# A change to a kernel

A Trainium2 kernel in raw Bass. Each change is traced through the code before it is run; then its result is given, and at the end why.

## The inputs

From the reference program:

~~~python
D_MODEL = 1024
BATCH = 1
SEQ = 512
DEPTH = 2
PLE_DIM = 256
HEAD_DIM = 64
SB_WIDTH = D_MODEL // 4
SB_HEADS = SB_WIDTH // HEAD_DIM
MLA_WIDTH = D_MODEL // 2
MLA_HEADS = MLA_WIDTH // HEAD_DIM
MLA_NOPE_DIM = 64
MLA_ROPE_DIM = 32
MLA_V_DIM = HEAD_DIM
MLA_Q_RANK = 384
MLA_KV_RANK = 256
CONV_WIDTH = D_MODEL // 4
CONV_K = 3
MIX_WIDTH = SB_WIDTH + MLA_WIDTH + CONV_WIDTH
IN_SIZES = (SB_WIDTH, SB_WIDTH, SB_WIDTH,
            MLA_Q_RANK, MLA_KV_RANK, MLA_ROPE_DIM,
            CONV_WIDTH, CONV_WIDTH, CONV_WIDTH)
IN_WIDTH = sum(IN_SIZES)
D_FF = 2816
Q_BLOCK = 128
ROPE_BASE = 10000.0
EPS = 1e-6
NEG_INF = -1e30
DEPTH_2 = 1
POOL_WINDOWS = (2, 4, 8, 16)
POOL_GROUPS = len(POOL_WINDOWS)
POOL_WIDTH = D_MODEL // 2
POOL_GROUP_DIM = POOL_WIDTH // POOL_GROUPS
RNN_WIDTH = D_MODEL
RNN_HEADS = 16
RNN_HEAD_DIM = RNN_WIDTH // RNN_HEADS
RNN_CONV = 4
LRU_C = 8.0
D_FF_2 = 3 * D_MODEL
FFN_CONV = 3
N_BRANCH = 2
RMS_EPS = 1e-6
IN_POOL = POOL_WIDTH
def setup_inputs(seed=0):
    out = dict(first_inputs(seed))
    for name, value in second_inputs(seed + 1).items():
        if name != "x":
            out[name + "_2"] = value
    return out
def setup_inputs(seed=0):
    import zlib
    import numpy as np
    out = dict(_drawn_inputs(seed))
    spreads = {}
    factors = {'g_mla_q': 7.43,
     'g_mla_kv': 4.621,
     'g_ffn2_post': 2.736,
     'g_ple_pre': 3.691,
     'g_mix_post_2': 2.882,
     'pool_scale_2': 3.359,
     'b_rg_gates_2': 50.554,
     'g_ffn_post_2': 3.14,
     'ffn_conv_b_2': 8.0,
     'g_ple_gate_2': 8.0,
     'g_ple_post_2': 6.029,
     'conv_b_2': 3.296}
    for name, (base, spread) in spreads.items():
        noise = np.random.default_rng([zlib.crc32(name.encode()), seed]).standard_normal(out[name].shape)
        drawn = base * np.exp(spread * noise) if base else spread * noise
        out[name] = __import__('jax').numpy.asarray(drawn.astype(out[name].dtype))
    for name, factor in factors.items():
        out[name] = (out[name] * factor).astype(out[name].dtype)
    return out
~~~

## The kernel

This version passes the check below. Parts that the changes do not touch are left out, as marked.

~~~python
from contextlib import ExitStack
import numpy as np
import concourse.bass as bass
from concourse import mybir
F32 = mybir.dt.float32
F32R = mybir.dt.float32r
BF16 = mybir.dt.bfloat16
I32 = mybir.dt.int32
ACT = mybir.ActivationFunctionType
ALU = mybir.AluOpType
AXX = mybir.AxisListType.X
P = 128
T = 512
TC = T // P
D = 1024
DC = D // P
LAYERS = 2
FF = 2816
FF2 = 3072
EPS = 1e-6
NRAW = 2
FIRST = 8
NSPLIT = 4
UNIT = 1024
# ... lines 25 to 27 left out
ROPE = 32
QK = HD + ROPE
# ... lines 30 to 32 left out
POOL_WINDOWS = (2, 4, 8, 16)
NEG_INF = -1e30
ROPE_BASE = 10000.0
# ... lines 36 to 41 stand in the diff
    def done(self, *events):
        self.count += self.step
        for event in events:
            assert self.table.get(event, self.count) == self.count, event
            self.table[event] = self.count
        return self.handle, self.step
    def at(self, *event):
        return self.handle, self.table[event] if self.counted else 1
# ... lines 50 to 68 left out
def layer_of(s):
    return s // 4
class Weights:
    def __init__(self, a):
        self.a, self.units, self.place = a, [], {}
# ... lines 74 to 82 left out
    def add(self, key, *parts):
        self.place[key] = len(self.units)
        self.units.append(parts)
    def rows(self, name, layer, first, k, col, width):
        source = self.a[name][layer, first:first + k * P, col:col + width]
        return source.rearrange("(k p) n -> p k n", p=P), (k, width)
    def heads(self, name, layer, first, width, lo, hi):
        source = self.a[name][layer, first:first + P, :].rearrange("p (h c) -> p h c", c=width)
        return source[:, :, lo:hi], (MLA_HEADS, hi - lo)
    def ffn(self, s):
        l = layer_of(s) if s < 8 else 0
        gate, up, down, width, shift = (
# ... lines 95 to 100 stand in the diff
        for k in range(width // P):
            self.add((s, "down", k), self.rows(down, l, k * P, 1, 0, D))
    def mix(self, s):
        l = layer_of(s)
        for no, (col, width) in enumerate(((512, 512), (1024, 512), (1440, 512), (1952, 256), (0, 512))):
# ... lines 106 to 136 left out
    def first(self, s):
# ... lines 138 to 145 left out
    def tiles(self):
        own = {u: NSPLIT + i for s in range(len(STAGES)) for i, u in enumerate(self.held(s))}
        own.update({u: 2 * NSPLIT + i for s in (4, 8) for i, u in enumerate(self.first(s)[:2])})
        tile, before, last, ring = [], [], {}, 0
        for u in range(len(self.units)):
            t = own.get(u, ring % NSPLIT)
            ring += u not in own
            tile.append(t)
# ... lines 154 to 166 stand in the diff
            assert cursor[0] <= nc.sbuf_usable_end, (cursor[0], nc.sbuf_usable_end)
            return start
        def at(name, shape, dt, offset):
            return nc.alloc_sbuf_tensor_at(name, shape, dt, offset=int(offset))
        def sb(name, shape, dt=F32):
            size = 4
            for n in shape[1:]:
                size *= n
            return at(name, shape, dt, take(size))
        X = sb("X", [P, DC, T])
        halves_at = cursor[0]
        HH = sb("HH", [P, DC, T], F32R)
        HL = sb("HL", [P, DC, T], F32R)
        hid_at = take(96 * KB)
        raw = [sb(f"raw{i}", [P, UNIT]) for i in range(NRAW)]
        WH = [sb(f"WH{i}", [P, UNIT], F32R) for i in range(NSPLIT)]
        WL = [sb(f"WL{i}", [P, UNIT], F32R) for i in range(NSPLIT)]
        R = sb("R", [P, T])
        RP = sb("RP", [P, T])
        g_at = cursor[0]
        G = [sb(f"G{i}", [P, T]) for i in range(2)]
        U = [sb(f"U{i}", [P, T]) for i in range(2)]
# ... lines 189 to 195 left out
        first_gains = sb("first_gains", [P, DC])
        eps = sb("eps", [P, 1])
        tiny = sb("tiny", [P, 1])
        first_means = sb("first_means", [P, 16])
# ... lines 200 to 205 stand in the diff
        ntri = consts[:, 3 * P:4 * P]
        mask01 = consts[:, 4 * P:5 * P]
# ... lines 208 to 213 left out
        sinT = at("sinT", [P, T], F32, rope_at + 2 * KB)
        def hid_tile(name, shape, kb, dt=F32):
# ... lines 216 to 223 stand in the diff
        QM = hid_tile("QM", [P, MLA_HEADS, T], 12)
        KM = hid_tile("KM", [P, MLA_HEADS, T], 28)
# ... lines 226 to 243 left out
        PTOK = hid_tile("PTOK", [P, 2, T], 44)
# ... lines 245 to 249 left out
        SQC = hid_tile("SQC", [P, 4, HALF], 44)
        E = hid_tile("E", [P, DC, T], 28)
        SQY = [hid_tile(f"SQY{i}", [P, HALF], 24 + i) for i in range(2)]
# ... lines 253 to 256 left out
        TOTAL_Y = [U[0][:, h * HALF:(h + 1) * HALF] for h in range(2)]
# ... lines 258 to 274 left out
        pw = at("pw", [P, TC, P], F32, rope_at)
        lam = at("lam", [P, 3, 8], F32, rope_at + 2 * KB)
# ... lines 277 to 283 stand in the diff
        act = sem("s_scalar")
        vec = sem("s_vector")
        pool = sem("s_gpsimd")
        params_in = sem("s_params", 16)
        gains_in = sem("s_first_gains", 16)
        consts_in = sem("s_consts", 16)
        first_gate_in = [sem(f"s_first_gate{i}", 16) for i in range(5)]
        x_in = [sem(f"s_x_chunk{i}", 16) for i in range(DC)]
        x_second_in = sem("s_x_second_halves", 16)
        pos_in = sem("s_positions", 16)
        tokens_in = sem("s_tokens", 16)
        rope_in = sem("s_rope", 16)
        small_in = sem("s_small", 16)
# ... lines 297 to 302 stand in the diff
        first_row = 0
        for name, k in layer_rows:
# ... lines 305 to 307 left out
        for part in second_rows:
# ... lines 309 to 316 left out
        def pre_gain(s, n):
            if s == 0:
                return first_gains[:, n:n + 1]
            if s > 7:
                return gain(("g_mix_pre", "g_ffn_pre", "g_ple_gate")[s - 8], s, n)
            return gain(("g_ffn1_pre", "g_mix_pre", "g_ffn2_pre", "g_ple_pre")[s % 4], s, n)
# ... lines 323 to 330 left out
        def part(h):
            return slice(h * HALF, (h + 1) * HALF)
# ... lines 333 to 343 left out
        y_place = {q: i for i, q in enumerate(y_order)}
        def y_at(s, h, n):
# ... lines 346 to 352 stand in the diff
                e.wait_ge(*pe.at("unit", W[s, "down", (11, 5, 9, 13)[tile_of[u] - NSPLIT]]))
            elif s is not None and STAGES[s] == "mix":
                e.wait_ge(*pe.at("unit", W[s, "out", 0]))
            elif u in first_units[4] + first_units[8] and tile_of[u] >= 2 * NSPLIT:
                e.wait_ge(*pe.at("unit", W[3 if u in first_units[4] else 7, "proj", 1]))
            elif before_in_tile[u] is not None:
# ... lines 359 to 365 stand in the diff
            n = W.size(u)
            e.wait_ge(*high.at(u))
            e.tensor_tensor(WL[tile_of[u]][:, 0:n], raw[raw_of(u)][:, 0:n], WH[tile_of[u]][:, 0:n].bitcast(F32),
                            ALU.subtract).then_inc(*low.done((u,)))
# ... lines 370 to 374 left out
        MIX_AHEAD = {s: [W[s, "in", no, kp] for no in range(1, 5) for kp in range(4)] +
# ... lines 376 to 379 left out
        STEPS = MLA_HEADS // 2 * TC
# ... lines 381 to 388 left out
        def value_bank(t):
            return (2, 3, 6, 7)[t]
# ... lines 391 to 409 stand in the diff
            if u == 0:
                for j in range(2):
                    e.dma_start(tile[:, j:j + 1, :], source[:, j:j + 1, :]).then_inc(*first_gate_in[j].done((0, j)))
                    e.dma_start(X[:, j, part(0)], a["x"][j][:, part(0)]).then_inc(*x_in[j].done(("x", 0, j)))
                e.dma_start(X[:, 0:2, part(1)], a["x"][0:2, :, part(1)].rearrange("c p t -> p c t")).then_inc(
                    *x_second_in.done(("x", 1)))
            else:
                e.dma_start(tile, source).then_inc(*first_gate_in[u + 1].done((u,)))
                for n in (2 * u, 2 * u + 1):
                    e.dma_start(X[:, n, :], a["x"][n]).then_inc(*x_in[n].done(("x", n)))
        def sync_between(e, u):
            if u == 4:
# ... lines 422 to 428 stand in the diff
                    e.wait_ge(*vec.at("k_rope", s))
                    e.wait_ge(*vec.at("v_turned", s, 1))
                    e.dma_start(KM[rows32, :, :], KR[rows32, :].unsqueeze(1).to_broadcast([ROPE, MLA_HEADS, T])
# ... lines 432 to 464 left out
        def trio(e, o, wh, wl, ah, al, start, stop, skip=False):
            e.matmul(o, wh, ah, start=start, stop=False, skip_group_check=skip)
            e.matmul(o, wl, ah, start=False, stop=False, skip_group_check=skip)
            return e.matmul(o, wh, al, start=False, stop=stop, skip_group_check=skip)
        def high_of(u):
            return WH[tile_of[u]]
        def low_of(u):
            return WL[tile_of[u]]
# ... lines 473 to 516 left out
        def tensor_group(e, s, name, units, cols, banks, free, after={}, early=None):
# ... lines 518 to 540 left out
            def chunk(u, i, j, columns):
                kc, c = 2 * u + j, cols(i, j)
                return trio(e, ps[i][:, columns], high_of(u)[:, c], low_of(u)[:, c], HH[:, kc, columns],
                            HL[:, kc, columns], kc == 0 and i in (1, 3), kc == DC - 1)
# ... lines 545 to 565 left out
        def tensor_first_group(e, s, name, cols, free):
            units = first_units[s]
# ... lines 568 to 591 left out
        def group_banks(g):
            return range(4) if g % 2 == 0 else range(4, DC)
        def second_free(s):
            if STAGES[s] == "ple":
                return [[act.at("y_scale", s, 1)], [vec.at("gated", s, 1, 5)], [vec.at("gated", s, 1, 6)]]
            return [[act.at("y_scale", s, 1)], [y_at(s, 1, 5)], [y_at(s, 1, 6)]]
# ... lines 598 to 601 left out
        def tensor_first_rows(e, units, operand, ready, free, banks=range(DC)):
# ... lines 603 to 631 left out
        def tensor_last_rows(e, s, units, operand, ready, free, banks=range(DC)):
# ... lines 633 to 635 left out
            for h in range(2):
                order = ([(k, b) for k in held for b in range(4)] + [(k, b) for b in range(4, DC) for k in held]
                         if h == 0 else [(k, b) for b in range(DC) for k in held])
                for k, b in order:
                    u = units[k]
                    if h == 0 and b == 0:
                        e.wait_ge(*low.at(u))
                        for wait in ready(k):
                            e.wait_ge(*wait)
# ... lines 645 to 650 left out
                    events = ([("y", s, h, b)] if k == nk - 1 else []) + ([("unit", u)] if h and b == DC - 1 else [])
                    if events:
                        last.then_inc(*pe.done(*events))
                    if h and b == 2 and k == nk - 1:
# ... lines 655 to 660 stand in the diff
                first = (i % 2) * 512 + j * 256 + (i // 2) * P
                return slice(first, first + P)
# ... lines 663 to 676 stand in the diff
            return PTH2 if s == LAST else PTH
        def token_low(s):
            return PTL2 if s == LAST else PTL
        def tensor_embeddings(e, s, c, first_bank, free):
            u = W[s, "proj", c]
            e.wait_ge(*low.at(u))
            e.wait_ge(*vec.at("tokens_low", s))
            for i in range(4):
                b = first_bank + i
                for wait in free[i]:
                    e.wait_ge(*wait)
# ... lines 688 to 701 left out
            tensor_group(e, s, "gate", [W[s, "gate", 0, kp] for kp in range(4)], wide, range(4),
                         [[act.at("embedding", s, b)] for b in range(4)], {(3, 1, 0): both_squares})
        def tensor_ple(e, s):
            tensor_first_gates(e, s)
            units = [W[s, "gate", 1, kp] for kp in range(4)]
            def products(h, i, kp, squares=False):
# ... lines 708 to 731 left out
        def tensor_last(e, s):
            tensor_first_gates(e, s)
            units = [W[s, "gate", 1, kp] for kp in range(4)]
            for i in range(4):
                b = 4 + i
                e.wait_ge(*{6: act.at("embedding_scale"), 7: act.at("x_scale", s)}.get(b, act.at("embedding", s, b)))
                for h, columns in enumerate(LAST_COLUMNS if i == 3 else (slice(0, T),)):
                    if h:
                        e.wait_ge(*vec.at("gated", s, 3))
                    target = ps[3 if h else b][:, columns]
# ... lines 742 to 756 left out
        def tensor_mix(e, s):
# ... lines 758 to 761 left out
            def keys_rope():
                e.wait_ge(*vec.at("rope_weights", s, DC - 1))
                e.wait_ge(*act.at("x_scale", s))
                for kc in range(DC):
                    rows = slice(kc % 4 * ROPE, kc % 4 * ROPE + ROPE)
# ... lines 767 to 987 left out
        def tensor_mix2(e, s):
# ... lines 989 to 1023 left out
            units = [W[s, "pool_out", k] for k in range(4)]
# ... lines 1025 to 1038 left out
                        [[vec.at("pool_gated", s, b)] for b in range(DC)])
            tensor_last_rows(e, s, [W[s, "o", k] for k in range(8)],
                        lambda k: (HH[:, k, :], HL[:, k, :]), lambda k: [vec.at("merged_low", s, k)],
# ... lines 1042 to 1049 stand in the diff
            e.wait_ge(*pe.at("x_squares", s))
            inverse_root(e, R[:], ps[7][:], D, "x_scale", s)
        def scalar_x_sum_high(e, s):
            e.wait_ge(*vec.at("x_sum", s))
# ... lines 1054 to 1060 stand in the diff
                target = SQC[:, n - 4, :]
            elif n:
                i = y_place[s, h, n]
                target = SQY[i % 2][:]
                if STAGES[s] == "ple" and n < 6:
                    e.wait_ge(*vec.at("y_sum", s, 1, 3))
                elif i >= 2:
                    e.wait_ge(*vec.at("y_sum", *y_order[i - 2]))
            e.activation(target, source, ACT.Square).then_inc(*act.done(("y_square", s, h, n)))
        def scalar_products(e, s, h, n):
            e.wait_ge(*pe.at("y", s, h, n))
            scalar_y_square(e, s, h, n, ps[n][:, part(h)])
            e.activation(Y[:, n, part(h)], ps[n][:, part(h)], ACT.Copy, scale=post_gain(s, n)).then_inc(*act.done(
# ... lines 1074 to 1170 left out
        def scalar_first_high(e, u, c, *event):
            e.activation(WH[tile_of[u]][:, c], raw[raw_of(u)][:, c], ACT.Copy).then_inc(*high.done(event))
        def scalar_first_input(e, n, columns, *halves):
            e.activation(HH[:, n, columns], X[:, n, columns], ACT.Copy, scale=pre_gain(0, n)).then_inc(*act.done(
                *[("h_high", 0, h, n) for h in halves]))
        def scalar_masks(e):
            e.wait_ge(*consts_in.at("consts"))
            e.wait_ge(*pe.at("warm"))
            for i, c0 in enumerate((0, 5 * P, 6 * P)):
                e.activation(masks[:, i, :], consts[:, c0:c0 + P], ACT.Copy).then_inc(*act.done(("masks", i)))
            e.wait_ge(*act.at("masks", 2))
            e.activation(round_ones[:], ones, ACT.Copy).then_inc(*act.done(("round_ones",)))
        def scalar_tables(e):
# ... lines 1184 to 1190 stand in the diff
                ahead = ([W[s, "gu", g + 1, kp] for kp in range(4)] if g < n_groups - 1 else
                         [W[s, "down", k] for k in range(4)])
                if g == 1 and s in (2, 6):
                    scalar_tokens(e, s + 1, PTOK)
# ... lines 1195 to 1219 left out
        def scalar_tokens(e, s, tokens):
            e.wait_ge(*tokens_in.at("tokens", s))
            if s == LAST:
                e.wait_ge(*pe.at("unit", W[s - 1, "down", 15]))
            e.activation(token_high(s)[:], tokens[:], ACT.Copy).then_inc(*act.done(("tokens_high", s)))
# ... lines 1225 to 1227 left out
        def scalar_ple(e, s):
            units = first_units[s + 1]
# ... lines 1230 to 1293 left out
        def scalar_mix(e, s):
            ahead = list(MIX_AHEAD[s])
# ... lines 1296 to 1583 left out
        def vector_tables(e):
            e.wait_ge(*pos_in.at("positions"))
            e.tensor_copy(ang[:], posi[:]).then_inc(*vec.done(("angle", 0)))
            e.wait_ge(*consts_in.at("consts"))
            e.wait_ge(*vec.at("angle", 0))
            e.tensor_scalar(ang[:], ang[:], inv, None, ALU.mult).then_inc(*vec.done(("angle",)))
            for name, t, quarter in (("sin", sinT, 0.0), ("cos", cosT, 0.25)):
                e.wait_ge(*(vec.at("angle") if name == "sin" else vec.at("sin")))
                e.tensor_scalar(turns[:], ang[:], 1.0 / TWO_PI, quarter, ALU.mult, ALU.add).then_inc(*vec.done((name, 0)))
                e.wait_ge(*vec.at(name, 0))
                e.tensor_scalar(turns[:], turns[:], MAGIC, MAGIC, ALU.add, ALU.subtract).then_inc(*vec.done((name, 1)))
                e.wait_ge(*vec.at(name, 1))
                stt(e, t[:], turns[:], -C1, ang[:], ALU.mult, ALU.add).then_inc(*vec.done((name, 2)))
                for i, c in enumerate((-C2, -C3)):
                    e.wait_ge(*vec.at(name, 2 + i))
                    stt(e, t[:], turns[:], c, t[:], ALU.mult, ALU.add).then_inc(*vec.done((name, 3 + i)))
                e.wait_ge(*vec.at(name, 4))
                e.tensor_scalar(t[:], t[:], quarter * TWO_PI, 3.1415925, ALU.add, ALU.min).then_inc(*vec.done((name, 5)))
                e.wait_ge(*vec.at(name, 5))
                e.tensor_scalar(t[:], t[:], -3.1415925, None, ALU.max).then_inc(*vec.done((name,)))
# ... lines 1604 to 1610 left out
        def vector_x_sum(e, s, h, m):
# ... lines 1612 to 1617 left out
            if m == 3 and h == 1:
                for half in range(2):
                    e.wait_ge(*vec.at("x_pairs", s, half, 3))
                e.tensor_tensor(TZ[:, :, part(0)], TZ[:, :, part(0)], TZ[:, :, part(1)], ALU.add).then_inc(*vec.done(
                    ("x_sum", s)))
        def vector_x_sum_low(e, s):
            e.wait_ge(*act.at("x_sum_high", s))
            e.tensor_tensor(two(XSL), TZ[:, :, part(0)], two(XSH).bitcast(F32), ALU.subtract).then_inc(*vec.done(
                ("x_sum_low", s)))
# ... lines 1627 to 1635 stand in the diff
            if STAGES[s] == "ple":
                for n in (2 * m, 2 * m + 1):
                    e.wait_ge(*vec.at("y", s, h, n))
                    y = Y[:, n, part(h)]
# ... lines 1640 to 1661 left out
        def vector_end(e, s):
# ... lines 1663 to 1705 left out
        def vector_tokens(e, s, tokens):
            e.wait_ge(*act.at("tokens_high", s))
            e.tensor_tensor(token_low(s)[:], tokens[:], token_high(s)[:].bitcast(F32), ALU.subtract).then_inc(*vec.done(
# ... lines 1709 to 1715 stand in the diff
                ahead = ([W[s, "gu", g + 1, kp] for kp in range(4)] if g < n_groups - 1 else
                         [W[s, "down", k] for k in range(4)])
# ... lines 1718 to 1723 left out
                if g == 0:
                    e.wait_ge(*act.at("x_scale", s))
# ... lines 1726 to 1756 left out
        def vector_conv_columns(e, s, g):
            taps = par[:, cs["ffn_conv_w_2"]:cs["ffn_conv_w_2"] + 72].rearrange("p (k c) -> p k c", k=3)
            bias = cs["ffn_conv_b_2"] + 2 * g
# ... lines 1760 to 1777 left out
        def vector_ple(e, s):
            units = first_units[s + 1]
# ... lines 1780 to 2329 left out
        def gpsimd_mix2(e, s):
            for g in range(4):
                width = POOL_WINDOWS[g]
# ... lines 2333 to 2336 left out
                while step < width:
                    dst = U[side]
# ... lines 2339 to 2356 left out
        def _(e):
            sync_program(e)
        @block.scalar
        def _(e):
            scalar_program(e)
        @block.vector
        def _(e):
            vector_program(e)
        @block.gpsimd
        def _(e):
            gpsimd_program(e)
        @block.tensor
        def _(e):
# ... lines 2370 to 2401 left out
def layout(inputs):
# ... lines 2403 to 2408 left out
    rows = [v[name][l].reshape(k, P) for l in range(LAYERS) for name, k in layer]
# ... lines 2410 to 2412 left out
    v["params"] = np.ascontiguousarray(np.concatenate(rows).T)
    v["constants"] = constant_table()
    return v
# ... lines 2416 to 2422 stand in the diff
        aps[name] = nc.dram_tensor(f"in_{name}", v.shape, mybir.dt.from_np(v.dtype), kind="ExternalInput").ap()
    out = nc.dram_tensor("out_x", (DC, P, T), F32, kind="ExternalOutput").ap()
# ... lines 2425 to 2427 left out
~~~

## The check

Each version is built for the chip and then run in the instruction-level simulator with its race detector on. The run must end, and the outputs must be finite and agree with the reference within bounds. A version can fail by a data race, a semaphore race, a deadlock, NaN or inf, wrong values, a read of memory that it has not written, or a refusal by the build. The simulator fills memory that was never written with NaN and refuses most reads of bytes that still belong to an earlier tile. The race detector takes semaphore waits and drains, with what follows from them, as order. Queue order serves between TensorE's matmuls and transposes, except in the row-tile case below; on another engine it does not order a compute instruction's write after an earlier compute instruction's read, whatever the distance. It also counts as data races, when nothing orders them, two engines on one PSUM bank and 32-partition quadrant, reads included; two matmuls from different row tiles of one tiling mode into one bank and quadrant; and two Pool instructions in which different Q7 cores both read or both write the same 16 partitions, the cores being counted from each operand's start partition. A wait on an engine's compute instruction covers its earlier compute instructions. Most reads of SBUF or PSUM bytes last written under another tensor's name are refused, padding included.

## Change 1, to the kernel above

~~~diff
--- before.py
+++ after.py
@@ -36,6 +36,13 @@
 CONSTS = 8 * P + 1 + 16 + 64
 KB = 1024
 HALF = T // 2
+SEVEN = (0, 2, 4, 6)
+SEVEN_GROUPS = range(2, 10)
+PHASES = 7
+EXTRA = 4
+QUARTERS = ((0, 0), (0, 1), (1, 1), (1, 0))
+SPLIT_OF = ((0, 0), (0, 0), (0, 0), (1, 0), (0, 1), (1, 1), (0, 0))
+FREED = ((0, 1), (1, 1), (1, 0), (0, 0))
 class Signal:
     def __init__(self, handle, step=1):
         self.handle, self.step, self.count, self.table, self.counted = handle, step, 0, {}, False
@@ -95,6 +102,10 @@
             ("w_up_2", "w_up_2", "w_down_2", FF2, FF2) if s > 8 else
             ("w1_gate", "w1_up", "w1_down", FF, 0) if s % 4 == 0 else ("w2_gate", "w2_up", "w2_down", FF, 0))
         for g in range(width // 256):
+            if s in SEVEN and g in SEVEN_GROUPS:
+                for ph in range(PHASES):
+                    self.add((s, "seven", g, ph))
+                continue
             for kp in range(4):
                 self.add((s, "gu", g, kp), self.rows(gate, l, kp * 256, 2, g * 256, 256),
                          self.rows(up, l, kp * 256, 2, g * 256 + shift, 256))
@@ -154,13 +165,51 @@
             before.append(last.get(t))
             last[t] = u
         return tile, before
+    def quarter(self, s, g, q):
+        parts = []
+        for name in (("w1_gate", "w1_up") if s % 4 == 0 else ("w2_gate", "w2_up")):
+            rows = self.a[name][layer_of(s), :, g * 256 + q[1] * P:g * 256 + (q[1] + 1) * P]
+            parts.append((rows.rearrange("(k j p) n -> p k j n", j=2, p=P)[:, :, q[0], :], (4, P)))
+        return parts
+    def loads(self):
+        names = {u: key for key, u in self.place.items()}
+        order, slot_of, held_by, turn, queue = [], {}, {}, 0, []
+        def load(key, parts, slot, stage=None):
+            order.append((key, parts, slot, held_by.get(slot), stage))
+            slot_of[key], held_by[slot] = slot, key
+        for u, parts in enumerate(self.units):
+            name = names[u]
+            s = name[0]
+            if name[1] == "seven":
+                if name[3]:
+                    continue
+                first = name[2] == SEVEN_GROUPS[0]
+                if first:
+                    queue = [NRAW + FIRST + EXTRA - 1, turn, 1 - turn, *range(NRAW + FIRST, NRAW + FIRST + EXTRA - 1)]
+                    untouched = set(queue[3:])
+                for q in QUARTERS:
+                    slot = queue.pop(0)
+                    load((s, name[2], q), self.quarter(s, name[2], q), slot, s if slot in untouched else None)
+                    untouched.discard(slot)
+                queue += [slot_of[s, name[2], q] for q in FREED]
+            elif s in SEVEN and name[1] == "gu" and name[2] > SEVEN_GROUPS[-1]:
+                slot = queue.pop(0)
+                load(u, parts, slot)
+                queue.append(slot)
+                turn = min(range(NRAW), key=queue.index)
+            elif u < FIRST:
+                load(u, parts, NRAW + u)
+            else:
+                load(u, parts, turn)
+                turn = 1 - turn
+        return order, slot_of
     def size(self, u):
-        return sum(shape[0] * shape[1] for _, shape in self.units[u])
+        return sum(shape[0] * shape[1] for _, shape in self.units[u]) or UNIT
 def build_program(nc, a, out):
     with ExitStack() as ctx:
         def sem(name, step=1):
             return Signal(ctx.enter_context(nc.semaphore(name)), step)
-        cursor = [16 * KB + 128]
+        cursor = [KB + 128]
         def take(size):
             start = cursor[0]
             cursor[0] += (size + 31) // 32 * 32
@@ -200,6 +249,11 @@
         stats = sb("stats", [P, 12])
         masks = sb("masks", [P, 3, P], BF16)
         fw_cols = sb("fw_cols", [P, 4, 2])
+        spare_raw = sb("spare_raw", [P, UNIT])
+        P1C = sb("P1C", [P, 2, HALF])
+        Q5C = sb("Q5C", [P, 2, HALF])
+        VE = sb("VE", [P, T])
+        C = at("C", [P, 2, 2, 2, HALF], F32, g_at)
         ident = consts[:, 0:P]
         ones = consts[:, P:2 * P]
         nones = consts[:, 2 * P:3 * P]
@@ -216,8 +270,16 @@
             return at(name, shape, dt, hid_at + kb * KB)
         HIDH = hid_tile("HIDH", [P, 24, T], 0, F32R)
         HIDL = hid_tile("HIDL", [P, 24, T], 48, F32R)
+        HIDF = hid_tile("HIDF", [P, 22, T], 0)
+        HIDL_LOW = hid_tile("HIDL_LOW", [P, 22, T], 0, F32R)
+        HIDH_HIGH = hid_tile("HIDH_HIGH", [P, 22, T], 48, F32R)
+        HF = hid_tile("HF", [P, DC, T], 8)
+        SH = hid_tile("SH", [P, 4, 4, HALF], 48, F32R)
+        SF = hid_tile("SF", [P, 4, 4, HALF], 64)
+        SL = hid_tile("SL", [P, 4, 4, HALF], 64, F32R)
         Y = hid_tile("Y", [P, DC, T], 0)
         raw += [hid_tile(f"first_raw{i}", [P, UNIT], 28 + 4 * i) for i in range(FIRST)]
+        raw += [hid_tile(f"extra_raw{i}", [P, UNIT], 80 + 4 * i) for i in range(EXTRA - 1)] + [spare_raw]
         QS = hid_tile("QS", [P, 2, T], 0)
         KS = hid_tile("KS", [P, 2, T], 4)
         VS = hid_tile("VS", [P, TC, 256], 8)
@@ -277,7 +339,7 @@
         CG = [at(f"CG{j}", [P, T], F32, rope_at + 2 * KB * j) for j in range(2)]
         banks = ctx.enter_context(nc.psum_tensor("banks", [P, DC, T], F32))
         ps = [banks[:, i, :] for i in range(DC)]
-        landed = [sem(f"s_weights_landed{i}", 16) for i in range(NRAW + FIRST)]
+        landed = [sem(f"s_weights_landed{i}", 16) for i in range(NRAW + FIRST + EXTRA)]
         high = sem("s_weights_high")
         low = sem("s_weights_low")
         pe = sem("s_tensor")
@@ -297,6 +359,8 @@
         stored = sem("s_stored", 16)
         W = Weights(a)
         tile_of, before_in_tile = W.tiles()
+        loads, slot_of = W.loads()
+        product_of = {W[s, "seven", g, ph]: (s, g, ph) for s in SEVEN for g in SEVEN_GROUPS for ph in range(PHASES)}
         first_units = [W.first(s) for s in range(len(STAGES))]
         layer_rows, second_rows = param_rows()
         cp, cs, widths = {}, {}, []
@@ -346,7 +410,23 @@
             return (vec if STAGES[s] == "ple" else act).at("y", s, h, n)
         held_units = [W.held(s) for s in range(len(STAGES))]
         def raw_of(u):
-            return NRAW + u if u < FIRST else u % NRAW
+            if u in product_of:
+                s, g, ph = product_of[u]
+                return slot_of[s, g, SPLIT_OF[ph]]
+            return slot_of[u]
+        def raw_quarter(s, g, q):
+            return raw[slot_of[s, g, q]]
+        def quarter_landed(s, g, q):
+            return landed[slot_of[s, g, q]].at((s, g, q))
+        def slot_free(key):
+            if isinstance(key, int):
+                return low.at(key)
+            s, g, q = key
+            if q == (1, 0):
+                return vec.at("weight_sum", s, g, 6)
+            return low.at(W[s, "seven", g, {(0, 1): 4, (1, 1): 5, (0, 0): 6}[q]])
+        def third(bank):
+            return ps[bank][:].rearrange("p (u c) -> p u c", u=2)
         def tiles_free(e, u):
             s = next((s for s in range(len(STAGES)) if u in held_units[s]), None)
             if s is not None and STAGES[s] == "ffn":
@@ -359,7 +439,11 @@
                 e.wait_ge(*pe.at("unit", before_in_tile[u]))
         def split_high(e, u):
             n = W.size(u)
-            e.wait_ge(*landed[raw_of(u)].at(u))
+            if u not in product_of:
+                e.wait_ge(*landed[raw_of(u)].at(u))
+            else:
+                s, g, ph = product_of[u]
+                e.wait_ge(*(quarter_landed(s, g, SPLIT_OF[ph]) if ph in (0, 3, 5) else vec.at("weight_sum", s, g, ph)))
             tiles_free(e, u)
             e.activation(WH[tile_of[u]][:, 0:n], raw[raw_of(u)][:, 0:n], ACT.Copy).then_inc(*high.done((u,)))
         def split_low(e, u):
@@ -391,19 +475,21 @@
         def sb_weights(p):
             return SW if p else SW_FIRST[:, :, 2:2 + TC, :]
         def sync_program(e):
-            for u, parts in enumerate(W.units):
-                sync_between(e, u)
-                if u >= FIRST + NRAW:
-                    e.wait_ge(*low.at(u - NRAW))
-                start = 0
+            for key, parts, slot, earlier, stage in loads:
+                sync_between(e, key)
+                if stage is not None:
+                    e.wait_ge(*pe.at("gate_up0", stage, 3))
+                elif earlier is not None:
+                    e.wait_ge(*slot_free(earlier))
+                start, size = 0, sum(shape[0] * shape[1] for _, shape in parts)
                 for source, (k, width) in parts:
-                    tile = raw[raw_of(u)][:, start:start + k * width]
+                    tile = raw[slot][:, start:start + k * width]
                     tile = tile.rearrange("p (k n) -> p k n", k=k)
-                    if u in first_units[0] and start == 0:
-                        sync_first_gate(e, u, tile, source)
+                    if key in first_units[0] and start == 0:
+                        sync_first_gate(e, key, tile, source)
                     else:
-                        e.dma_start(tile, source).then_inc(*landed[raw_of(u)].done(
-                            (u,) if start + k * width == W.size(u) else (u, start)))
+                        e.dma_start(tile, source).then_inc(*landed[slot].done(
+                            (key,) if start + k * width == size else (key, start)))
                     start += k * width
             sync_store(e)
         def sync_first_gate(e, u, tile, source):
@@ -422,7 +508,7 @@
                 e.dma_start(par[:], a["params"]).then_inc(*params_in.done(("params",)))
                 e.dma_start(consts[:], a["constants"]).then_inc(*consts_in.done(("consts",)))
             if u == W[0, "down", 6]:
-                e.wait_ge(*vec.at("hidden_low", 0, FF // P - 1))
+                e.wait_ge(*vec.at("hidden", 0, FF // P - 1))
                 e.dma_start(posi[:], a["positions"].to_broadcast([P, T])).then_inc(*pos_in.done(("positions",)))
             for s in (1, 5):
                 if u == W[s, "key"]:
@@ -655,6 +741,36 @@
                         tensor_first_squares(e, s)
         def wide(i, j):
             return slice(j * 512 + i * P, j * 512 + i * P + P)
+        def group_free(s, g):
+            if s in SEVEN and g in SEVEN_GROUPS:
+                return [[act.at("c21", s, g)], [vec.at("c11", s, g)], [vec.at("c12", s, g)],
+                        [vec.at("evacuated", s, g % 2, 3)]]
+            return [[vec.at("evacuated", s, g, i)] for i in range(4)]
+        def tensor_seven(e, s, g):
+            x, y, z = group_banks(g)[:3]
+            x_free, y_free, z_free, _ = group_free(s, g - 2)
+            def chunk(j, t):
+                return lambda kp: (HH[:, 2 * kp + j, part(t)], HL[:, 2 * kp + j, part(t)])
+            def summed(i):
+                return lambda kp: (SH[:, i, kp, :], SL[:, i, kp, :])
+            products = ((x, True, chunk(0, 0), x_free),
+                        (z, True, summed(0), [*z_free, vec.at("input_low", s, 0)]),
+                        (x, False, summed(1), [act.at("p1", s, g), vec.at("input_low", s, 1)]),
+                        (y, True, chunk(1, 0), y_free),
+                        (x, False, summed(2), [act.at("u2", s, g), vec.at("input_low", s, 2)]),
+                        (z, False, summed(3), [act.at("q5", s, g), vec.at("input_low", s, 3)]),
+                        (x, False, chunk(1, 1), [act.at("u3", s, g)]))
+            for ph, (bank, opens, operand, waits) in enumerate(products):
+                u = W[s, "seven", g, ph]
+                e.wait_ge(*low.at(u))
+                for wait in waits:
+                    e.wait_ge(*wait)
+                for up in range(2):
+                    for kp in range(4):
+                        c = slice(up * T + kp * P, up * T + (kp + 1) * P)
+                        last = trio(e, ps[bank][:, part(up)], high_of(u)[:, c], low_of(u)[:, c], *operand(kp),
+                                    opens and up == kp == 0, kp == 3, not (opens and up == 0))
+                last.then_inc(*pe.done(("seven", s, g, ph), ("unit", u)))
         def tensor_ffn(e, s):
             n_groups = groups(s)
             def cols(i, j):
@@ -663,14 +779,21 @@
             tensor_first_group(e, s, "gate_up0", cols, rows_free(s - 1) if s else [[]] * 4)
             for g in range(1, n_groups):
                 if g > 1:
-                    free = [[vec.at("evacuated", s, g - 2, i)] for i in range(4)]
+                    free = group_free(s, g - 2)
                 else:
-                    free = second_free(s - 1) + [[act.at("x_scale", s)]] if s else [[], [], [], [act.at("x_scale", s)]]
+                    free = (second_free(s - 1) if s else [[], [], []]) + [[act.at("x_scale", s)]]
+                    if s in SEVEN:
+                        free[3].append(vec.at("variance", s))
+                if s in SEVEN and g in SEVEN_GROUPS:
+                    tensor_seven(e, s, g)
+                    continue
                 tensor_group(e, s, f"gate_up{g}", [W[s, "gu", g, kp] for kp in range(4)], cols, group_banks(g), free,
                              early=(lambda: tensor_x_squares(e, s)) if g == 1 else None)
             tensor_last_rows(e, s, [W[s, "down", k] for k in range(2 * n_groups)],
-                             lambda k: (HIDH[:, k, :], HIDL[:, k, :]), lambda k: [vec.at("hidden_low", s, k)],
-                             [[vec.at("evacuated", s, n_groups - (1 if b in group_banks(n_groups - 1) else 2), b % 4)]
+                             lambda k: ((HIDH_HIGH if s in SEVEN else HIDH)[:, k, :],
+                                        (HIDL_LOW if s in SEVEN else HIDL)[:, k, :]),
+                             lambda k: [vec.at("hidden_low", s, k)],
+                             [group_free(s, n_groups - (1 if b in group_banks(n_groups - 1) else 2))[b % 4]
                               for b in range(DC)],
                              [*group_banks(n_groups), *group_banks(n_groups - 1)])
         def token_high(s):
@@ -1042,8 +1165,11 @@
                         [[vec.at("lru_gated", s, b)] for b in range(DC)])
         def ln_exp_table(e):
             e.preload_act_table_set("natural_log_exp_and_others")
-        def inverse_root(e, dst, source, width, *event):
-            e.activation(dst, source, ACT.Ln, bias=eps[:, 0:1], scale=1.0 / width).then_inc(*act.done((*event, "ln")))
+        def inverse_root(e, dst, source, width, *event, floor=True):
+            if floor:
+                e.activation(dst, source, ACT.Ln, bias=eps[:, 0:1], scale=1.0 / width).then_inc(*act.done((*event, "ln")))
+            else:
+                e.activation(dst, source, ACT.Ln, scale=1.0 / width).then_inc(*act.done((*event, "ln")))
             e.wait_ge(*act.at(*event, "ln"))
             e.activation(dst, dst, ACT.Exp, scale=-0.5).then_inc(*act.done(event))
         def scalar_x_scale(e, s):
@@ -1054,7 +1180,7 @@
             e.activation(two(XSH), TZ[:, :, part(0)], ACT.Copy).then_inc(*act.done(("x_sum_high", s)))
         def scalar_y_scale(e, s, h, bank):
             e.wait_ge(*pe.at("y_squares", s, h))
-            inverse_root(e, RP[:, part(h)], ps[bank][:, part(0)], D, "y_scale", s, h)
+            inverse_root(e, RP[:, part(h)], ps[bank][:, part(0)], D, "y_scale", s, h, floor=s not in SEVEN)
         def scalar_y_square(e, s, h, n, source):
             target = TOTAL_Y[h]
             if STAGES[s] == "ple" and h and n > 3:
@@ -1184,7 +1310,102 @@
             for name, table in (("sin", sinT), ("cos", cosT)):
                 e.wait_ge(*vec.at(name))
                 e.activation(table[:], table[:], ACT.Sin).then_inc(*act.done((name,)))
+        def after_seven(s, g, i):
+            return W[s, "seven", g + 1, i] if g < SEVEN_GROUPS[-1] else W[s, "gu", g + 1, i]
+        def scalar_sums(e, s):
+            e.wait_ge(*vec.at("x", s, 1, 3) if s else vec.at("h_low", 0, 1, 7))
+            for n in range(DC):
+                e.activation(HF[:, n, :], X[:, n, :], ACT.Copy, scale=pre_gain(s, n)).then_inc(*act.done(
+                    ("h_full", s, n)))
+        def scalar_sum_high(e, s, i):
+            e.wait_ge(*vec.at("input_sum", s, i))
+            if s == 0 and i == 0:
+                e.wait_ge(*low.at(FIRST - 1))
+            e.activation(SH[:, i, :, :], SF[:, i, :, :], ACT.Copy).then_inc(*act.done(("input_high", s, i)))
+        def scalar_copy(e, s, g, name, ph, bank, target, *waits):
+            e.wait_ge(*pe.at("seven", s, g, ph))
+            for wait in waits:
+                e.wait_ge(*wait)
+            e.activation(target, third(bank), ACT.Copy).then_inc(*act.done((name, s, g)))
+        def scalar_silu(e, s, g, j):
+            e.wait_ge(*vec.at("evacuated", s, g, 2 * j))
+            e.activation(G[j][:], G[j][:], ACT.Silu).then_inc(*act.done(("gate", s, g, j)))
+        def scalar_silu_half(e, s, g, t):
+            e.wait_ge(*vec.at("gate_scaled", s, g, t))
+            e.activation(C[:, 0, t, :, :], C[:, 0, t, :, :], ACT.Silu).then_inc(*act.done(("gate_half", s, g, t)))
+        def scalar_hidden_high(e, s, k):
+            e.wait_ge(*vec.at("hidden", s, k))
+            if k == 0:
+                e.wait_ge(*pe.at("seven", s, SEVEN_GROUPS[-1], 5))
+            if k == 16:
+                e.wait_ge(*low.at(W[s, "gu", SEVEN_GROUPS[-1] + 1, 3]))
+            e.activation(HIDH_HIGH[:, k, :], HIDF[:, k, :], ACT.Copy).then_inc(*act.done(("hidden_high", s, k)))
+        def scalar_c21(e, s, g):
+            scalar_copy(e, s, g, "c21", 6, group_banks(g)[0], C[:, :, 1, 0, :])
+        def scalar_seven(e, s):
+            ahead = [W[s, "gu", 1, kp] for kp in range(4)]
+            last = SEVEN_GROUPS[-1]
+            split_high(e, ahead[0])
+            scalar_x_sum_high(e, s)
+            split_high(e, ahead[1])
+            scalar_sums(e, s)
+            scalar_x_scale(e, s)
+            split_high(e, ahead[2])
+            split_high(e, ahead[3])
+            if s in (2, 6):
+                scalar_tokens(e, s + 1, PTOK)
+            scalar_silu(e, s, 0, 0)
+            scalar_silu(e, s, 0, 1)
+            scalar_sum_high(e, s, 0)
+            scalar_sum_high(e, s, 1)
+            for i in range(3):
+                split_high(e, after_seven(s, 1, i))
+                if i < 2:
+                    scalar_sum_high(e, s, 2 + i)
+            for g in SEVEN_GROUPS:
+                x, y, z = group_banks(g)[:3]
+                first = g == SEVEN_GROUPS[0]
+                if not first:
+                    scalar_c21(e, s, g - 1)
+                split_high(e, W[s, "seven", g, 3])
+                if first:
+                    scalar_silu(e, s, 1, 0)
+                    scalar_silu(e, s, 1, 1)
+                else:
+                    scalar_silu_half(e, s, g - 1, 1)
+                scalar_copy(e, s, g, "p1", 0, x, P1C[:], *([] if first else [vec.at("c11", s, g - 1)]))
+                split_high(e, W[s, "seven", g, 4])
+                scalar_copy(e, s, g, "q5", 1, z, Q5C[:], *([] if first else [vec.at("c22", s, g - 1)]))
+                split_high(e, W[s, "seven", g, 5])
+                scalar_copy(e, s, g, "u2", 2, x, C[:, :, 0, 1, :],
+                            vec.at("hidden", s, 3) if first else vec.at("hidden_half", s, g - 1, 0))
+                split_high(e, W[s, "seven", g, 6])
+                split_high(e, after_seven(s, g, 0))
+                scalar_copy(e, s, g, "u3", 4, x, C[:, :, 1, 1, :],
+                            vec.at("hidden", s, 3) if first else vec.at("hidden_half", s, g - 1, 1))
+                split_high(e, after_seven(s, g, 1))
+                split_high(e, after_seven(s, g, 2))
+                scalar_silu_half(e, s, g, 0)
+            scalar_c21(e, s, last)
+            split_high(e, W[s, "gu", last + 1, 3])
+            scalar_silu_half(e, s, last, 1)
+            for k in range(4):
+                for i in range(3):
+                    scalar_hidden_high(e, s, 3 * k + i)
+                split_high(e, W[s, "down", k])
+            scalar_silu(e, s, last + 1, 0)
+            scalar_silu(e, s, last + 1, 1)
+            for k in range(4, FF // P):
+                split_high(e, W[s, "down", k])
+                if 8 + k < FF // P:
+                    scalar_hidden_high(e, s, 8 + k)
+                if s == 0 and k == 10:
+                    scalar_tables(e)
+            scalar_end(e, s)
         def scalar_ffn(e, s):
+            if s in SEVEN:
+                scalar_seven(e, s)
+                return
             n_groups = groups(s)
             second = s > 8
             for g in range(n_groups):
@@ -1627,9 +1848,12 @@
         def vector_y_sum(e, s, h, n):
             e.wait_ge(*act.at("y_square", s, h, n))
             if n > 1:
-                e.wait_ge(*vec.at("y_sum", s, h, n - 1))
+                e.wait_ge(*(vec.at("y_floor", s, h) if n == 2 and s in SEVEN else vec.at("y_sum", s, h, n - 1)))
             e.tensor_tensor(TOTAL_Y[h], TOTAL_Y[h], SQY[y_place[s, h, n] % 2][:], ALU.add).then_inc(*vec.done(
                 ("y_sum", s, h, n)))
+            if n == 1 and s in SEVEN:
+                e.wait_ge(*vec.at("y_sum", s, h, 1))
+                e.tensor_tensor(TOTAL_Y[h], TOTAL_Y[h], VE[:, part(h)], ALU.add).then_inc(*vec.done(("y_floor", s, h)))
         def vector_x(e, s, h, m, then=None):
             if m == 0:
                 e.wait_ge(*act.at("y_scale", s, h))
@@ -1709,7 +1933,146 @@
                 ("tokens_low", s)))
         def scaled(e, o, bank, s, *event):
             return e.tensor_tensor(o, ps[bank][:], R[:], ALU.mult).then_inc(*vec.done(event))
+        def vector_variance(e, s):
+            e.wait_ge(*act.at("x_scale", s, "ln"))
+            e.tensor_scalar(VE[:], ps[7][:], EPS / P, EPS * EPS * D / P, ALU.mult, ALU.add).then_inc(*vec.done(
+                ("variance", s)))
+        def vector_sums(e, s):
+            def quarter(t, j):
+                return HF[:, j:DC:2, part(t)]
+            def put(i, one, other, op):
+                e.tensor_tensor(SF[:, i, :, :], one, other, op).then_inc(*vec.done(("input_sum", s, i)))
+            e.wait_ge(*act.at("h_full", s, DC - 1))
+            put(0, quarter(1, 0), quarter(1, 1), ALU.subtract)
+            put(2, quarter(0, 0), quarter(1, 0), ALU.subtract)
+            e.wait_ge(*vec.at("input_sum", s, 0))
+            put(1, SF[:, 0, :, :], quarter(0, 0), ALU.subtract)
+            e.wait_ge(*vec.at("input_sum", s, 1))
+            if s == 4:
+                e.wait_ge(*pe.at("unit", first_units[4][0]))
+            put(3, quarter(0, 1), SF[:, 1, :, :], ALU.add)
+        def vector_sum_low(e, s, i):
+            e.wait_ge(*act.at("input_high", s, i))
+            e.tensor_tensor(SL[:, i, :, :], SF[:, i, :, :], SH[:, i, :, :].bitcast(F32), ALU.subtract).then_inc(
+                *vec.done(("input_low", s, i)))
+        def vector_weight_sum(e, s, g, ph):
+            if g > SEVEN_GROUPS[-1]:
+                return
+            into, other = {1: ((0, 0), (0, 1)), 2: ((0, 0), (1, 1)), 4: ((0, 1), (1, 1)), 6: ((0, 0), (1, 0))}[ph]
+            e.wait_ge(*quarter_landed(s, g, other))
+            target = raw_quarter(s, g, into)
+            e.tensor_tensor(target[:], target[:], raw_quarter(s, g, other)[:], ALU.add).then_inc(*vec.done(
+                ("weight_sum", s, g, ph)))
+        def vector_gate_scale(e, s, g, j):
+            e.wait_ge(*pe.at(f"gate_up{g}", s, 2 * j))
+            scaled(e, G[j][:], group_banks(g)[2 * j], s, "evacuated", s, g, 2 * j)
+        def vector_hidden(e, s, g, j):
+            e.wait_ge(*act.at("gate", s, g, j))
+            e.wait_ge(*pe.at(f"gate_up{g}", s, 2 * j + 1))
+            e.tensor_tensor(HIDF[:, 2 * g + j, :], G[j][:], ps[group_banks(g)[2 * j + 1]][:], ALU.mult).then_inc(
+                *vec.done(("evacuated", s, g, 2 * j + 1), ("hidden", s, 2 * g + j)))
+        def vector_c11(e, s, g):
+            e.wait_ge(*act.at("p1", s, g))
+            e.wait_ge(*pe.at("seven", s, g, 3))
+            e.tensor_tensor(C[:, :, 0, 0, :], P1C[:], third(group_banks(g)[1]), ALU.add).then_inc(*vec.done(
+                ("c11", s, g)))
+        def vector_c22(e, s, g):
+            e.wait_ge(*act.at("u3", s, g))
+            e.tensor_tensor(C[:, :, 1, 1, :], Q5C[:], C[:, :, 1, 1, :], ALU.subtract).then_inc(*vec.done(("c22", s, g)))
+        def vector_c12(e, s, g):
+            e.wait_ge(*act.at("u2", s, g))
+            e.wait_ge(*pe.at("seven", s, g, 5))
+            e.tensor_tensor(C[:, :, 0, 1, :], third(group_banks(g)[2]), C[:, :, 0, 1, :], ALU.subtract).then_inc(
+                *vec.done(("c12", s, g)))
+        def vector_half_scale(e, s, g, t):
+            if t:
+                e.wait_ge(*act.at("c21", s, g))
+                e.wait_ge(*vec.at("c22", s, g))
+            else:
+                e.wait_ge(*vec.at("c11", s, g))
+                e.wait_ge(*vec.at("c12", s, g))
+            e.tensor_tensor(C[:, 0, t, :, :], C[:, 0, t, :, :], R[:, part(t)].unsqueeze(1).to_broadcast([P, 2, HALF]),
+                            ALU.mult).then_inc(*vec.done(("gate_scaled", s, g, t)))
+        def vector_half_hidden(e, s, g, t):
+            e.wait_ge(*act.at("gate_half", s, g, t))
+            e.tensor_tensor(HIDF[:, 2 * g:2 * g + 2, part(t)], C[:, 0, t, :, :], C[:, 1, t, :, :], ALU.mult).then_inc(
+                *vec.done(("hidden_half", s, g, t), *([("hidden", s, 2 * g), ("hidden", s, 2 * g + 1)] if t else [])))
+        def vector_hidden_low(e, s, k):
+            e.wait_ge(*act.at("hidden_high", s, k))
+            e.tensor_tensor(HIDL_LOW[:, k, :], HIDF[:, k, :], HIDH_HIGH[:, k, :].bitcast(F32), ALU.subtract).then_inc(
+                *vec.done(("hidden_low", s, k)))
+        def vector_seven(e, s):
+            ahead = [W[s, "gu", 1, kp] for kp in range(4)]
+            last = SEVEN_GROUPS[-1]
+            split_low(e, ahead[0])
+            vector_x_sum_low(e, s)
+            split_low(e, ahead[1])
+            vector_sums(e, s)
+            vector_variance(e, s)
+            split_low(e, ahead[2])
+            e.wait_ge(*act.at("x_scale", s))
+            vector_gate_scale(e, s, 0, 0)
+            vector_gate_scale(e, s, 0, 1)
+            split_low(e, ahead[3])
+            if s in (2, 6):
+                vector_tokens(e, s + 1, PTOK)
+            vector_hidden(e, s, 0, 0)
+            vector_hidden(e, s, 0, 1)
+            vector_sum_low(e, s, 0)
+            vector_sum_low(e, s, 1)
+            for i in range(3):
+                split_low(e, after_seven(s, 1, i))
+                if i < 2:
+                    vector_weight_sum(e, s, 2, i + 1)
+                    vector_sum_low(e, s, 2 + i)
+            for g in SEVEN_GROUPS:
+                vector_weight_sum(e, s, g, 4)
+                if g == SEVEN_GROUPS[0]:
+                    vector_gate_scale(e, s, 1, 0)
+                    vector_gate_scale(e, s, 1, 1)
+                    split_low(e, W[s, "seven", g, 3])
+                    vector_hidden(e, s, 1, 0)
+                    vector_hidden(e, s, 1, 1)
+                else:
+                    vector_half_scale(e, s, g - 1, 1)
+                    split_low(e, W[s, "seven", g, 3])
+                    vector_half_hidden(e, s, g - 1, 1)
+                split_low(e, W[s, "seven", g, 4])
+                split_low(e, W[s, "seven", g, 5])
+                vector_weight_sum(e, s, g, 6)
+                split_low(e, W[s, "seven", g, 6])
+                vector_c11(e, s, g)
+                split_low(e, after_seven(s, g, 0))
+                vector_weight_sum(e, s, g + 1, 1)
+                split_low(e, after_seven(s, g, 1))
+                vector_c22(e, s, g)
+                vector_weight_sum(e, s, g + 1, 2)
+                vector_c12(e, s, g)
+                vector_half_scale(e, s, g, 0)
+                split_low(e, after_seven(s, g, 2))
+                vector_half_hidden(e, s, g, 0)
+            vector_half_scale(e, s, last, 1)
+            split_low(e, W[s, "gu", last + 1, 3])
+            vector_half_hidden(e, s, last, 1)
+            for k in range(4):
+                for i in range(3):
+                    vector_hidden_low(e, s, 3 * k + i)
+                split_low(e, W[s, "down", k])
+            for j in range(2):
+                vector_gate_scale(e, s, last + 1, j)
+            for j in range(2):
+                vector_hidden(e, s, last + 1, j)
+            for k in range(4, FF // P):
+                split_low(e, W[s, "down", k])
+                if 8 + k < FF // P:
+                    vector_hidden_low(e, s, 8 + k)
+                if s == 0 and k == 10:
+                    vector_tables(e)
+            vector_end(e, s)
         def vector_ffn(e, s):
+            if s in SEVEN:
+                vector_seven(e, s)
+                return
             n_groups = groups(s)
             second = s > 8
             for g in range(n_groups):
@@ -2416,7 +2779,7 @@
 def kernel(**inputs):
     import concourse.bacc as bacc
     from concourse.bass_utils import run_bass_kernel_spmd
-    nc = bacc.Bacc("TRN2", target_bir_lowering=False, num_devices=1)
+    nc = bacc.Bacc("TRN2", target_bir_lowering=False, num_devices=1, dynamic_dma_scratch_size=KB)
     arrays, aps = {}, {}
     for name, v in layout(inputs).items():
         arrays[f"in_{name}"] = v
~~~

### Trace

1. Hunks in order.
 - Constants for seven-product groups 2 to 9 of stages 0, 2, 4, 6.
 - `Weights` gets 7 empty units per such group, plus `quarter` and `loads`. `size` falls back to `UNIT`.
 - The cursor starts at 1 KiB + 128, with `dynamic_dma_scratch_size=KB`.
 - New tiles are `spare_raw` 4 KiB, `P1C`, `Q5C` and `VE` 2 KiB each, and `C` over G/U. Overlays `HIDF`, `HIDL_LOW`, `HIDH_HIGH`, `HF`, `SH`, `SF`, `SL` and three extra raws are added.
 - Four more `landed` semaphores; `raw_of`, `slot_free`, `split_high`, `sync_program` and the positions wait change.
 - PE gets `tensor_seven` and `group_free`. `inverse_root` gets `floor`.
 - ScalarE and VectorE get `scalar_seven` and `vector_seven`, and `y_floor` is added.

2. Space: 4 + 2 + 2 + 2 = 10 KiB is added and 15 KiB is released at the bottom. `C` is 2·2·2·256·4 = 8 KiB, exactly G0, G1, U0, U1. The sum shrinks.

3. Is the algebra right? Let a, b, c, d be inputs (t0,j0), (t0,j1), (t1,j0), (t1,j1). The input sums are c−d, c−d−a, a−c and b+c−d−a. The weights by phase are w00; w00+w01; w00+w01+w11; w10; w01+w11; w11; and the sum of all four. C11 = P0+P3 = w00a+w10b. C12 = (P1+P5)−(P0+P2) = w01a+w11b. C22 = P1−(P0+P2+P4) = w01c+w11d. C21 = P0+P2+P4+P6 = w00c+w10d. All four are correct. The slice `up * T + kp * P` matches two parts of (4, 128), and `HF[:, j:DC:2]` matches chunk 2·kp+j.

4. Is the dropped scale of `up` repaired? Only the gate is multiplied by R, so the norm needs eps·(ss/D+eps). `VE` is (ss·EPS + EPS²·D)/128 per partition. Summed over 128 partitions and divided by D, that gives exactly this term. `floor=False` then drops the bias. Consistent.

5. PSUM: do two engines meet in a bank? Product 0 opens x, `p1` copies it, and product 2 waits for `p1`. Product 4 waits for `u2` and product 6 for `u3`, and group g+2 waits for `c21`. Bank z waits for `q5`, then for `c12`; y waits for `c11`. The start flag falls only on up = 0, kp = 0. The Trainium skill's PSUM page says that this clears the whole bank's bits, so the up = 1 half overwrites first and later products add. Bank 7 in group 1 waits for both `x_scale` and `variance`. Nothing is open here.

6. Slots: with turn = t, the queue for group 2 is 13, t, 1−t, 10, 11, 12. Group 2 takes 13, t, 1−t, 10. Group 3 takes 11, 12, t, 1−t, where t is freed by low of phase 4 and 1−t by low of phase 5. Group 4 takes 10, 13, 12, t. Group 9 leaves the (1,0) and (0,0) slots of group 8 in front, so group 10 loads its four units without waiting on itself. Every freeing event precedes its need in the vector stream, so no cycle appears. Each `landed` count is waited on before its slot is refilled.

7. C over G: the last group's `vector_gate_scale(10, 1)` writes G1 after `vector_half_hidden(9, 1)` read those bytes on VectorE. Is there a wait? `split_low` of down 2 waits for its high, which waited for a landing. That DMA waited for low of down 0, issued after the read. Closed. In group 2, `c11` follows `split_low` of phase 6. Its high is queued behind `u2`, which waited for `hidden` 3. Closed. For g = 3, product 3 needs low(3, phase 3), issued after `half_hidden(2,0)`, so `c11(3)` is ordered too.

8. Hidden overlays: `SH` at 48 to 64 KiB meets `HIDH_HIGH` 0 to 7, and k == 0 waits for product 5 of group 9, the last reader of SH/SL. Extra raws at 80 to 92 KiB meet k = 16 to 21, and k == 16 waits for low of gu 10, 3. Stage 0 waits for `low.at(FIRST - 1)` before SH covers first raws. The placement of the held tiles is in left-out lines.

9. The weight sums rewrite raw in place. Group 2, from the `for i in range(3)` loop: `split_low(e, after_seven(s, 1, 0))` computes WL = raw − WH, reading raw slot 13, the (0,0) quarter. The next vector instruction is `vector_weight_sum(e, s, 2, 1)`, with `e.wait_ge(*quarter_landed(s, g, other))` for (0,1), then `e.tensor_tensor(target[:], target[:], ...)`, which writes slot 13. Is that write ordered after the read by `split_low`?

10. The only wait between them is the landing of (0,1). Its DMA went to slot t, whose earlier holder, if any, was an older unit, so at most it waited for a low count below this one. ScalarE's read of slot 13 is covered by the high wait inside `split_low`, but VectorE's own read is not. No wait on `low.at` of phase 0 or anything downstream of it stands there. The check states that queue order outside TensorE does not order a write after an earlier read. The Trainium skill on VectorE likewise describes DRAIN as a start gap rather than a visibility fence.

11. A middle group behaves alike. For g = 5, `split_low(e, after_seven(s, g, 0))` is directly followed by `vector_weight_sum(e, s, g + 1, 1)`. The (0,1) slot of group 6 was freed by low of (4, phase 6), before this read. The second sum follows `split_low` of phase 1 with only `c22` between in the loop. `c22` waits for `u3(5)`, which waits for `hidden_half(4, 1)`, also earlier. Open again. The last instance is g = 8, preparing group 9; at g = 9 the function returns.

12. Sums 4 and 6: sum 4 writes (0,1), last read by sum 1. High of phase 1 waited for that sum and `split_low` of phase 1 waited for the high, so it is ordered. Sum 6 writes (0,0), last read by `split_low` of phase 2. `half_hidden(g-1, 1)` waits for `gate_half`, which waited for `gate_scaled`, issued after that read. Group 2 has the same chain through `evacuated` and `gate`. Both close, and reads after writes for phases 1 and 2 close through high.

13. Weighing: algebra, banks, slots and overlays hold where visible. The unordered pair of step 10 is a write after a read on VectorE, present in each seven-product group from stage 0 on and independent of schedule. The forecast is a data race on a raw weight slot, first in stage 0, group 2. The main doubt is whether anything unseen orders it.

Verdict before the run: it fails with a data race (chance of passing: 21 in 100).

### Result

The version passed the check. It also gave the right result on a Trainium2 chip.

## Why change 1 passed

A near version failed with a data race:

~~~text
PsumBankConflict: PSUM bank conflict (core 0): DVE READ(banks) and the earlier Activation READ(banks) both use PSUM bank 7, partitions 0-31, and nothing orders them: the earlier instruction is Activation instruction #44 and engine DVE is only synchronized with Activation instructions through #43.
Prior Instruction I-1543 : ACT Activation wait:S[s_tensor]>=9 out=[dt.float32@R_62_set:[[512, 128], [1, 512]]] in=[dt.float32@banks_set+3584:[[4096, 128], [1, 512]], dt.float32@eps_73_set:[[1, 128], [1, 1]], 0.0009765625, 0] func=ActivationFunctionType.Ln  update:S[s_scalar]++1
[cut]
~~~

From that version to this one:

~~~diff
--- before.py
+++ after.py
@@ -1935,5 +1935,5 @@
             return e.tensor_tensor(o, ps[bank][:], R[:], ALU.mult).then_inc(*vec.done(event))
         def vector_variance(e, s):
-            e.wait_ge(*pe.at("x_squares", s))
+            e.wait_ge(*act.at("x_scale", s, "ln"))
             e.tensor_scalar(VE[:], ps[7][:], EPS / P, EPS * EPS * D / P, ALU.mult, ALU.add).then_inc(*vec.done(
                 ("variance", s)))
~~~

The place the near version proves fragile is bank 7 in `vector_variance`. After the sum-of-squares product, ScalarE reads `ps[7][:]` for the `Ln` of `x_scale`, and VectorE reads the same bank for `VE`. The near version waited only for `pe.at("x_squares", s)`, which orders both readers after TensorE but not against each other. Its message names this pair: a DVE read against Activation #44, with DVE synchronized only through #43. The prior instruction is the `Ln` with input `banks_set+3584`. This version waits for `act.at("x_scale", s, "ln")`, the event of that `Ln`, which itself follows the TensorE product. The rule that two reads on one bank and quadrant conflict is in the check, the message and the Trainium skill's PSUM page. Before group 1 reuses the bank, `free[3].append(vec.at("variance", s))` adds the VectorE reader to the `x_scale` wait.

The algebra holds by recount. `VE`, summed over 128 partitions and divided by D, supplies EPS·(ss/D + EPS), so `floor=False` loses nothing.

The in-place `weight_sum` 1 and 2 show no printed wait against the preceding `split_low` read. The passing run did not report them. Why the detector accepts them is not shown. Likely it accepts them because of the sum's own read of `target`, but that is not run separately.

The trace in hindsight. The forecast was wrong. Steps 10, 11 and 13 made the `split_low` read followed by `vector_weight_sum` the forecast race, at 21 in 100 to pass, taking the check's sentence on queue order as settling this in-place case. The recount of waits stands, but the run contradicts the conclusion. Step 10 also leaned on the Trainium skill's VectorE warning, whose measured cases are a read after a write. `e.tensor_tensor(target[:], target[:], ...)` after `split_low` is a write after a read, so that warning did not support the finding. That the sum itself first reads `target` was printed and never weighed.

Step 5 asked whether two engines meet in a bank, yet for bank 7 it checked only the waits before group 1 reuses it. It never visited the two readers, `e.wait_ge(*act.at("x_scale", s, "ln"))` in `vector_variance` beside the `Ln` in `scalar_x_scale`, so the riskiest access was left unnamed. Steps 3, 4 and 6 recount correctly.

To carry over. When a change adds a second engine's read of a PSUM bank and quadrant, check that one reader is ordered after the other, for instance by a wait for the other's event, since a shared wait on the TensorE producer does not separate them. Do not cite a measured read-after-write hazard on VectorE for a write after a read: that is covered by the check's sentence on queue order, which the run did not apply to this in-place case.
